# A change to a kernel

A Trainium2 kernel in Tile. Each change is traced through the code before it is run; then its result is given, and at the end why.

## The inputs

From the reference program:

~~~python
D_MODEL = 1024
BATCH = 1
SEQ = 2048
DEPTH = 1
DN_HEADS = 4
DN_HEAD_DIM = 128
DN_WIDTH = DN_HEADS * DN_HEAD_DIM
DN_QKV_WIDTH = 3 * DN_WIDTH
DN_CONV = 4
DN_CHUNK = 64
SWA_HEADS = 8
SWA_KV_HEADS = 2
SWA_HEAD_DIM = 64
SWA_GROUP = SWA_HEADS // SWA_KV_HEADS
SWA_WIDTH = SWA_HEADS * SWA_HEAD_DIM
SWA_KV_WIDTH = SWA_KV_HEADS * SWA_HEAD_DIM
WINDOW = 128
SWA_BLOCK = 128
REL_BUCKETS = 32
REL_MAX_DIST = 128
N_BRANCHES = 2
D_FF = ((8 * D_MODEL // 3 + 255) // 256) * 256
D_IN = DN_QKV_WIDTH + DN_WIDTH + 2 * DN_HEADS + SWA_WIDTH + 2 * SWA_KV_WIDTH + N_BRANCHES * D_MODEL
EPS = 1e-6
kernel_name = "hybrid_gdn_swa_gated_merge"
_drawn_inputs = setup_inputs
def setup_inputs(seed: int = 0) -> dict:
    key = jax.random.key(seed)
    ks = jax.random.split(key, 20)
    f32 = jnp.float32
    L = DEPTH
    def nrm(k, shape, scale):
        return jax.random.normal(k, shape, f32) * scale
    dt = jnp.exp(jax.random.uniform(ks[5], (L, DN_HEADS), f32, math.log(1e-3), math.log(1e-1)))
    return {
        "x": nrm(ks[0], (BATCH, SEQ, D_MODEL), 1.0),
        "attn_norm": 1.0 + nrm(ks[1], (L, D_MODEL), 0.02),
        "w_in": nrm(ks[2], (L, D_MODEL, D_IN), D_MODEL ** -0.5),
        "dn_conv": nrm(ks[3], (L, DN_CONV, DN_QKV_WIDTH), DN_CONV ** -0.5),
        "dn_a_log": jnp.log(jax.random.uniform(ks[4], (L, DN_HEADS), f32, 1.0, 16.0)),
        "dn_dt_bias": dt + jnp.log(-jnp.expm1(-dt)),
        "dn_out_norm": 1.0 + nrm(ks[6], (L, DN_HEAD_DIM), 0.02),
        "swa_q_norm": 1.0 + nrm(ks[7], (L, SWA_HEAD_DIM), 0.02),
        "swa_k_norm": 1.0 + nrm(ks[8], (L, SWA_HEAD_DIM), 0.02),
        "swa_sinks": nrm(ks[9], (L, SWA_HEADS), 0.5),
        "rel_bias": nrm(ks[10], (REL_BUCKETS, SWA_HEADS), 0.1),
        "w_branch_dn": nrm(ks[11], (L, DN_WIDTH, D_MODEL), DN_WIDTH ** -0.5),
        "w_branch_swa": nrm(ks[12], (L, SWA_WIDTH, D_MODEL), SWA_WIDTH ** -0.5),
        "w_out": nrm(ks[13], (L, D_MODEL, D_MODEL), D_MODEL ** -0.5),
        "ffn_norm": 1.0 + nrm(ks[14], (L, D_MODEL), 0.02),
        "w_gate": nrm(ks[15], (L, D_MODEL, D_FF), D_MODEL ** -0.5),
        "w_up": nrm(ks[16], (L, D_MODEL, D_FF), D_MODEL ** -0.5),
        "w_down": nrm(ks[17], (L, D_FF, D_MODEL), D_FF ** -0.5),
    }
def setup_inputs(seed=0):
    import zlib
    import numpy as np
    out = dict(_drawn_inputs(seed))
    spreads = {}
    factors = {'attn_norm': 4.384,
     'dn_out_norm': 8.0,
     'swa_q_norm': 8.0,
     'swa_k_norm': 8.0,
     'swa_sinks': 200.0,
     'rel_bias': 24.277,
     'ffn_norm': 13.859}
    for name, (base, spread) in spreads.items():
        noise = np.random.default_rng([zlib.crc32(name.encode()), seed]).standard_normal(out[name].shape)
        drawn = base * np.exp(spread * noise) if base else spread * noise
        out[name] = __import__('jax').numpy.asarray(drawn.astype(out[name].dtype))
    for name, factor in factors.items():
        out[name] = (out[name] * factor).astype(out[name].dtype)
    return out
~~~

## The kernel

This version passes the check below. Parts that the changes do not touch are left out, as marked.

~~~python
from contextlib import ExitStack
import numpy as np
import concourse.bass as bass
import concourse.tile as tile
from concourse import mybir
from concourse._compat import with_exitstack
F32 = mybir.dt.float32
F32R = mybir.dt.float32r
I32 = mybir.dt.int32
AF = mybir.ActivationFunctionType
ALU = mybir.AluOpType
AX = mybir.AxisListType
P = 128
S = 2048
D = 1024
KT = D // P
TB = 512
NT = TB // P
NB = S // TB
NH = 4
NQ = 8
DH = 64
DFF = 2816
NF = DFF // P
FSPLIT = (4, 4, 4, 4, 6)
NU = 63
# ... lines 27 to 41 stand in the diff
    + [("wo", hf, u) for hf in range(2) for u in range(4)]
# ... lines 43 to 51 stand in the diff
        self.cp = pool("const", 1)
        self.tp = pool("tiny", 2)
        self.wp = pool("w", 3)
# ... lines 55 to 62 stand in the diff
        return self.up.tile([P] + list(shape), dt, name=name, tag="u")
    def d(self, shape, dt=F32, name="d"):
        return self.dp.tile([P] + list(shape), dt, name=name, tag="d")
    def pair(self, name):
        return [self.u([TB], F32R, name=name) for _ in range(2)]
    def tiny(self, shape, name, bufs=2):
        return self.tp.tile([P] + list(shape), F32, name=name, tag=name, bufs=bufs)
# ... lines 70 to 78 stand in the diff
        nc.sync.dma_start(out=raw[:, :n], in_=src)
        hl = []
        for j in range(2):
            hi = self.wp.tile([P, 528], F32R, name="whi", tag="whi", bufs=HB)
            lo = self.wp.tile([P, 528], F32R, name="wlo", tag="wlo", bufs=HB)
# ... lines 84 to 86 left out
            eng = nc.gpsimd if self.pool_subs and self.nsub % self.pool_subs == 0 else nc.vector
# ... lines 88 to 93 left out
        mm(ps, lh, rh, start=first, stop=False)
        mm(ps, lh, rl, start=False, stop=False)
        mm(ps, ll, rh, start=False, stop=last)
    def chan_gemm(self, ps, w, acts, k0=0):
# ... lines 98 to 127 stand in the diff
                    return
# ... lines 129 to 142 stand in the diff
        v.tensor_scalar(out=yi, in0=xi, scalar1=1, scalar2=None, op0=ALU.logical_shift_right)
        v.tensor_scalar(out=yi, in0=yi, scalar1=-1.0, scalar2=float(0x5F3759DF), op0=ALU.mult, op1=ALU.add)
        for _ in range(3):
            v.tensor_tensor(out=t, in0=y, in1=y, op=ALU.mult)
            v.scalar_tensor_tensor(out=t, in0=t, scalar=-0.5, in1=x, op0=ALU.mult, op1=ALU.mult)
            v.scalar_tensor_tensor(out=y, in0=t, scalar=1.5, in1=y, op0=ALU.add, op1=ALU.mult)
    def setup(self):
        nc, cp = self.nc, self.cp
        self.c = cp.tile([P, NCST], F32, name="cst_sb")
        nc.scalar.dma_start(out=self.c, in_=self.cst)
# ... lines 153 to 162 stand in the diff
        self.og = cp.tile([P, 1], F32, name="og")
        self.qkg = cp.tile([P, 2], F32, name="qkg")
        self.hp = cp.tile([P, 2, NH], F32, name="hp")
        self.snk = cp.tile([P, NQ], F32, name="snk")
# ... lines 167 to 179 left out
        nc.vector.tensor_scalar(out=self.nea, in0=self.nea, scalar1=-1.0, scalar2=None, op0=ALU.mult)
        self.ccar = cp.tile([P, 12, 3], F32, name="ccar")
        nc.vector.memset(self.ccar, 0.0)
# ... lines 183 to 220 stand in the diff
            ps = self.aux()
            for t in range(NT):
                nc.tensor.transpose(ps[:, t * P:(t + 1) * P], xns[t][k // 4][:, (k % 4) * P:(k % 4 + 1) * P], self.ident)
            h = self.pair("h")
            g = gain[:, k:k + 1]
# ... lines 226 to 256 stand in the diff
        r.ready = r.scales = False
        accs = [self.acc() for _ in range(NT)]
        for half in range(2):
            w = self.weights(("skv", half), 4)
            for j in range(2):
                for t in range(NT):
# ... lines 263 to 272 stand in the diff
        vt = self.u([NT, P], name="vt")
        ba = self.tiny([NT, 8], "ba")
        for t in range(NT):
# ... lines 276 to 282 stand in the diff
        v.tensor_reduce(out=st[:, 0], in_=ksq.rearrange("p t a d -> p (t a) d"), axis=AX.X, op=ALU.add)
        v.tensor_scalar(out=st[:, 0], in0=st[:, 0], scalar1=1.0 / DH, scalar2=EPS, op0=ALU.mult, op1=ALU.add)
        self.rsqrt(st[:, 1], st[:, 0], st[:, 2])
        kns = []
        for a in range(2):
            kn = self.u([NT, 2, DH], name="kn")
            rs = st[:, 1].rearrange("p (t a) -> p t a", a=2)[:, :, a].unsqueeze(2).broadcast_to([P, NT, DH])
# ... lines 290 to 296 stand in the diff
            for t in range(NT):
                nc.tensor.transpose(ps[:, t * P:(t + 1) * P], kns[a][:, t].rearrange("p e d -> p (e d)"), self.ident)
            kh, kl = self.pair("kt")
            nc.scalar.activation(kh, ps, AF.Copy)
# ... lines 301 to 307 stand in the diff
        nc.scalar.activation(be, ba[:, :, 0:4], AF.Tanh, scale=0.5)
        v.tensor_scalar(out=be, in0=be, scalar1=0.5, scalar2=0.5, op0=ALU.mult, op1=ALU.add)
        w = self.tiny([4, NT, NH], "spw")
        xa, uu, zz, rr = (w[:, i] for i in range(4))
# ... lines 312 to 323 left out
        v.scalar_tensor_tensor(out=rr, in0=xa, scalar=0.0, in1=rr, op0=ALU.max, op1=ALU.add)
        g = self.tiny([NH, NT], "g")
        v.tensor_tensor(out=g, in0=rr.rearrange("p t h -> p h t"),
# ... lines 327 to 333 stand in the diff
        nc.tensor.matmul(ps[:, 16:32], self.sl, gf, start=True, stop=True)
        eg = self.tiny([4, NH, NT], "eg")
        egf = eg.rearrange("p a h t -> p a (h t)")
# ... lines 337 to 345 stand in the diff
            w = self.weights(("sq", u), 2)
            for t in range(NT):
# ... lines 348 to 358 stand in the diff
        st = self.tiny([3, NT * NQ], "qst")
        for t in range(NT):
            nc.scalar.activation(qt[t].rearrange("p h d -> p (h d)"), accs[t], AF.Copy)
            qs = self.u([NQ, DH], name="qs")
            nc.scalar.activation(qs, qt[t], AF.Square)
            v.tensor_reduce(out=st[:, 0, t * NQ:(t + 1) * NQ], in_=qs, axis=AX.X, op=ALU.add)
        v.tensor_scalar(out=st[:, 0], in0=st[:, 0], scalar1=1.0 / DH, scalar2=EPS, op0=ALU.mult, op1=ALU.add)
        self.rsqrt(st[:, 1], st[:, 0], st[:, 2])
# ... lines 367 to 381 stand in the diff
        first = b == 0 and t == 0
        qT = [self.u([4, P], F32R, name="qT") for _ in range(2)]
        ps = self.aux().rearrange("p (h q) -> p h q", h=4)
        for hp in range(4):
            nc.tensor.transpose(ps[:, hp], qn[:, 2 * hp:2 * hp + 2].rearrange("p a d -> p (a d)"), self.ident)
        half = (slice(0, 64), slice(64, 128))
        for e in range(2):
            x, y = half[e], half[1 - e]
# ... lines 390 to 396 stand in the diff
        for a in range(2):
            st = self.tiny([4, 4], "ast", bufs=4)
            sts.append(st)
            for e in range(2):
                ps = self.aux().rearrange("p (h k) -> p h k", h=2)
# ... lines 402 to 410 stand in the diff
                for i in range(2):
                    h = 2 * i + e
                    v.tensor_tensor_reduce(out=L[:, i, cs], in0=ps[:, i, cs], in1=self.bias[:, a * 4 + h, cs],
                                           op0=ALU.add, op1=ALU.max, scale=1.0, scalar=-3e38,
                                           accum_out=st[:, 0, h:h + 1])
            mx, den, nm, es = (st[:, i] for i in range(4))
# ... lines 417 to 421 left out
            for h in range(4):
                L = Ls[a][h % 2][:, h // 2, cs]
                nc.scalar.activation(L, L, AF.Exp, bias=nm[:, h:h + 1], accum_out=den[:, h:h + 1])
            v.tensor_tensor(out=den, in0=den, in1=es, op=ALU.add)
# ... lines 426 to 462 stand in the diff
        r.st = self.tiny([10, NT], "dst", bufs=6)
        r.s2, r.gz, r.ready = [], None, False
        for ty in range(3):
            w = self.weights(("dn", hd, ty), 8)
# ... lines 467 to 473 stand in the diff
        st = r.st
        xr = self.d([TB + 4], name="xr")
        gp.tensor_copy(out=xr[:, 0:3], in_=self.ccar[:, ch])
        nc.scalar.activation(xr[:, 3:3 + TB], ps, AF.Copy)
        gp.tensor_copy(out=self.ccar[:, ch], in_=xr[:, TB:TB + 3])
        cv = self.u([TB], name="cv")
        nc.scalar.activation(cv, ps, AF.Copy, scale=self.cw[:, ch, 3:4])
        for j in range(3):
            v.scalar_tensor_tensor(out=cv, in0=xr[:, j:j + TB], scalar=self.cw[:, ch, j:j + 1],
                                   in1=cv, op0=ALU.mult, op1=ALU.add)
        th = self.d([TB], name="th")
        nc.scalar.activation(th, cv, AF.Tanh, scale=0.5)
# ... lines 486 to 492 stand in the diff
        pv = ps.rearrange("p (c d) -> p c d", c=NT)
        if ty < 2:
            jk = self.d([NT, P], name="jk")
            for c in range(NT):
                nc.scalar.activation(jk[:, c], pv[:, c], AF.Square, accum_out=st[:, ty, c:c + 1])
        if ty == 1:
# ... lines 499 to 509 left out
            v.tensor_tensor(out=r.kd, in0=pv, in1=st[:, 5].unsqueeze(2).broadcast_to([P, NT, P]), op=ALU.mult)
        if ty == 2:
# ... lines 512 to 518 stand in the diff
        ps = self.acc()
        yield from self.chan_gemm(ps, w, hs)
        gz = self.u([TB], name="gz")
# ... lines 522 to 531 stand in the diff
        st = r.st
        q2, k2 = r.s2
# ... lines 534 to 545 stand in the diff
        B = self.u([NT, P], name="B")
        QE = self.u([NT, P], name="QE")
        pss = [self.aux(), self.aux()]
        for ps, src in ((pss[0], k2), (pss[1], q2)):
# ... lines 550 to 557 left out
        rr = self.tiny([NT, 16], "rr")
# ... lines 559 to 567 left out
        be = []
        for q in range(2):
            e = self.bp.tile([P, NT, 16, 16], F32R, name="be", tag="be", bufs=2)
            (gp, v)[q].tensor_tensor(out=e, in0=bch[:, q].unsqueeze(2).broadcast_to([P, NT, 16, 16]),
                                     in1=self.i16.unsqueeze(1).unsqueeze(3).broadcast_to([P, NT, 16, 16]), op=ALU.mult)
            be.append(e)
# ... lines 574 to 584 stand in the diff
            sl = slice(2 * c2, 2 * c2 + 2)
            for q in range(2):
                nc.tensor.matmul(ps, self.blk, be[q][:, sl], start=q == 0, stop=q == 1)
            nc.scalar.activation(bb[:, sl].rearrange("p c a b -> p (c a b)"), ps, AF.Copy)
        for k in range(15):
            n = 15 - k
            v.tensor_tensor(out=tmp[:, :, 0:n], in0=bb[:, :, k, k + 1:], in1=rr[:, :, k:k + 1].broadcast_to([P, NT, n]),
# ... lines 592 to 625 stand in the diff
            cs = slice(c * P, (c + 1) * P)
            ps = self.aux().rearrange("p (a n) -> p a n", a=4)
            nc.tensor.matmul(ps[:, 0], k2[:, cs], S_, start=True, stop=True)
            nc.tensor.matmul(ps[:, 1], q2[:, cs], S_, start=True, stop=True)
# ... lines 630 to 648 stand in the diff
        v.tensor_tensor(out=st[:, 6], in0=st[:, 6], in1=st[:, 0], op=ALU.mult)
        v.tensor_scalar(out=st[:, 6], in0=st[:, 6], scalar1=EPS, scalar2=None, op0=ALU.add)
# ... lines 651 to 680 stand in the diff
        if m % 2 == 0:
            self.wbr = self.weights(("br", 0, m // 2), 8)
        ps = self.acc()
        yield from self.chan_gemm(ps, self.wbr, ydn, k0=4 * (m % 2))
# ... lines 685 to 690 left out
    def tok_gemm(self, key, acts, consume):
        n = len(acts)
        for half in range(2):
            accs = [self.acc() for _ in range(NT)]
            for u in range(n // 2):
                w = self.weights(key + (half, u), 2)
                for t in range(NT):
# ... lines 698 to 704 stand in the diff
        nc, v = self.nc, self.nc.vector
        w = self.weights(("up", f, 0), 8)
        pg = self.acc()
        yield from self.chan_gemm(pg, w, hs)
        th = self.u([TB], name="th")
        nc.scalar.activation(th, pg, AF.Tanh, scale=0.5)
# ... lines 711 to 719 left out
    def split(self, f, name="sp"):
        hl = self.pair(name)
        self.nc.scalar.activation(hl[0], f, AF.Copy)
# ... lines 723 to 772 stand in the diff
            h2 = []
# ... lines 774 to 780 stand in the diff
                for _ in range(nf):
                    acts.append((yield from self.ffn_up(h2, f)))
# ... lines 783 to 789 left out
                yield from self.tok_gemm(("down", part), acts, addf)
GATES_AT = 2
@with_exitstack
# ... lines 793 to 799 stand in the diff
    j = np.arange(P)[:, None]
# ... lines 801 to 807 stand in the diff
    flip = (i == P - 1 - j).astype(np.float32)
    dist = 255 - np.arange(384)
    n = np.maximum(dist, 0)
# ... lines 811 to 818 left out
def layout(inputs):
# ... lines 820 to 848 left out
    cst, flip, oh = shape_consts()
# ... lines 850 to 863 left out
def kernel(**inputs):
# ... lines 865 to 868 left out
    arrays, args = {}, {}
    host = layout(inputs)
    for name in _ORDER:
        a = np.ascontiguousarray(host[name])
        arrays[f"in_{name}"] = a
        args[name] = nc.dram_tensor(f"in_{name}", a.shape, mybir.dt.from_np(a.dtype), kind="ExternalInput").ap()
# ... lines 875 to 879 left out
~~~

## The check

Each version is built for the chip and then run in the instruction-level simulator with its race detector on. The run must end, and the outputs must be finite and agree with the reference within bounds. A version can fail by a data race, a semaphore race, a deadlock, NaN or inf, wrong values, a read of memory that it has not written, or a refusal by the build. The simulator fills memory that was never written with NaN and refuses most reads of bytes that still belong to an earlier tile. Tile gives a tile its slot at its first write; tiles of one tag take their slots in the order in which the code first writes them, while other ready work may be reordered; a deadlock over slots is found when the kernel is built.

## Change 1, to the kernel above

~~~diff
--- before.py
+++ after.py
@@ -27,15 +27,16 @@
 ND = 6
 HB = 4
 PSUB = 2
-LF = 1.2
+LF = 1.4
+MANUAL = 1
+LANES = 2
 LC = 200
 PRIO = 300
 EPS = 1e-6
 NEG = -1e30
-C_ID, C_SL, C_U, C_BS, C_M16, C_M32, C_M64 = range(7)
-C_BLK = 7
-C_I16 = 8 * P
-NCST = 8 * P + 16
+C_ID, C_SL, C_U, C_BS, C_M16, C_M32, C_BLK = range(7)
+C_I16 = 7 * P
+NCST = 7 * P + 16
 KEYS = (
     [("dn", h, ty) for h in range(NH) for ty in range(4)] + [("sq", u) for u in range(4)]
     + [("g", m, a) for m in range(KT) for a in range(2)] + [("br", a, j) for a in range(2) for j in range(KT // 2)]
@@ -43,9 +44,60 @@
     + [("up", f, a) for f in range(NF) for a in range(2)]
     + [("down", part, hf, u) for part in range(len(FSPLIT)) for hf in range(2) for u in range(FSPLIT[part] // 2)])
 UNITS = {k: i for i, k in enumerate(KEYS)}
+HOP = 220
+SLACK = 50
+class Estimate:
+    def __init__(self):
+        self.now = 0.0
+        self.done = 0.0
+        self.free = {}
+        self.ready = {}
+        self.banks = {}
+        self.seq = 0
+    def bank(self):
+        return min(self.banks.values())[1] + HOP if len(self.banks) == 8 else 0.0
+    def note(self, eng, name, args, kw):
+        aps = [(k, a) for k, a in list(enumerate(args)) + list(kw.items()) if hasattr(a, "tensor")]
+        outs = [a for k, a in aps if k in ("out", "accum_out", 0) and (k or "out" not in kw)]
+        ins = [a for k, a in aps if not any(a is o for o in outs)]
+        n = max(int(np.prod([d[1] for d in list(a.ap)[1:]])) for _, a in aps)
+        start = max([self.now, self.free.get(eng, 0.0)] + [self.ready.get(a.tensor.name, 0.0) + HOP for a in ins])
+        if eng == "tensor":
+            n = int(np.prod([d[1] for d in list(outs[0].ap)[1:]]))
+            f32 = any(a.dtype == F32 for a in ins)
+            end = start + max(n / 2.4 * (1 if not f32 else 2 if name == "transpose" else 4), 107 if f32 or n > 64 else 53)
+            self.now = end
+        else:
+            end = start + {"vector": 70 + n / 0.96, "scalar": 160 + n / 1.4, "gpsimd": 100 + n * 2.2}[eng]
+            self.free[eng] = end
+            self.done = max(self.done, end)
+        for a in outs:
+            self.ready[a.tensor.name] = end
+        for a in outs + ins:
+            if a.tensor.name in self.banks or eng == "tensor" and a is outs[0]:
+                self.seq += 1
+                self.banks[a.tensor.name] = (self.seq, end)
+                if len(self.banks) > 8:
+                    self.banks.pop(min(self.banks, key=lambda k: self.banks[k][0]))
+class Noted:
+    def __init__(self, obj, est, name=None):
+        self.obj, self.est, self.name = obj, est, name
+    def __getattr__(self, k):
+        f = getattr(self.obj, k)
+        if self.name is None:
+            return Noted(f, self.est, k) if k in ("vector", "scalar", "gpsimd", "tensor") else f
+        if k == "dma_start":
+            return f
+        def call(*args, **kw):
+            r = f(*args, **kw)
+            self.est.note(self.name, k, args, kw)
+            return r
+        return call
 class Emitter:
     def __init__(self, ctx, tc, ins, out, nblocks):
-        self.tc, self.nc, self.out = tc, tc.nc, out
+        self.tc, self.raw, self.out = tc, tc.nc, out
+        self.est = Estimate()
+        self.nc = Noted(tc.nc, self.est)
         self.__dict__.update(ins)
         self.nblocks = nblocks
         pool = lambda name, bufs, **kw: ctx.enter_context(tc.tile_pool(name=name, bufs=bufs, **kw))
@@ -55,8 +107,7 @@
         self.up = pool("u", NU)
         self.dp = pool("d", ND)
         self.bp = pool("b", 1)
-        self.pacc = pool("acc", 4, space=bass.MemoryType.PSUM)
-        self.paux = pool("aux", 4, space=bass.MemoryType.PSUM)
+        self.pacc = pool("acc", 8, space=bass.MemoryType.PSUM)
         self.nsub = 0
         self.pool_subs = 0
     def u(self, shape, dt=F32, name="u"):
@@ -70,9 +121,9 @@
     def acc(self):
         return self.pacc.tile([P, TB], F32, name="acc", tag="acc")
     def aux(self):
-        return self.paux.tile([P, TB], F32, name="aux", tag="aux")
+        return self.pacc.tile([P, TB], F32, name="aux", tag="acc")
     def weights(self, key, a):
-        nc = self.nc
+        nc = self.raw
         n = a * 264 if key[0] == "skv" else 1024
         src = self.w_skv[key[1]] if key[0] == "skv" else self.w_all[UNITS[key]]
         raw = self.wp.tile([P, 1056], F32, name="wraw", tag="wraw")
@@ -98,30 +149,28 @@
         n = len(acts)
         for k, a in enumerate(acts):
             self.mm3(ps, *w(k0 + k), a[0], a[1], k == 0, k == n - 1)
-            yield 648, 0
+            yield 0
     def tok_mm(self, ps, a, ts, wk, first, last):
         mm = self.nc.tensor.matmul
         mm(ps, a[0][:, ts], wk[0], start=first, stop=False)
         mm(ps, a[1][:, ts], wk[0], start=False, stop=False)
         mm(ps, a[0][:, ts], wk[1], start=False, stop=last)
     def spawn(self, gen):
-        self.sides.append([gen, self.now])
+        self.sides.append([gen, self.est.now])
     def drive(self, dense):
-        self.now = 0.0
+        est = self.est
+        est.now = 0.0
         while True:
-            side = next((x for x in self.sides if x[1] <= self.now), None)
+            side = next((x for x in self.sides if x[1] <= est.now), None)
+            if side is not None and est.bank() > est.now:
+                side = None
             if side is None and dense is not None:
-                step = next(dense, None)
-                if step is None:
+                step = next(dense, 1)
+                if step == 1:
                     dense = None
-                elif callable(step[1]):
-                    if not step[1]():
-                        wait, dense = (step[1], dense), None
-                        while not wait[0]():
-                            self.side_step(min(self.sides, key=lambda x: x[1]))
-                        dense = wait[1]
-                else:
-                    self.now += step[0]
+                elif callable(step):
+                    while not step():
+                        self.side_step(min(self.sides, key=lambda x: x[1]))
                 continue
             if side is None:
                 if not self.sides:
@@ -129,14 +178,17 @@
                 side = min(self.sides, key=lambda x: x[1])
             self.side_step(side)
     def side_step(self, side):
-        self.now = max(self.now, side[1])
+        est = self.est
+        est.now = max(est.now, side[1], est.bank())
+        est.done = 0.0
         with self.tc.high_priority(PRIO):
-            step = next(side[0], None)
-        if step is None:
+            step = next(side[0], self)
+        if step is self:
             self.sides.remove(side)
-            return
-        self.now += step[0]
-        side[1] = self.now + (step[1] * LF + LC if step[1] else 0)
+        elif isinstance(step, (int, float)):
+            side[1] = est.now + step
+        else:
+            side[1] = (est.done if step is None else max(est.ready[t.tensor.name] for t in step)) + HOP + SLACK
     def rsqrt(self, y, x, t):
         v = self.nc.vector
         yi, xi = y.bitcast(I32), x.bitcast(I32)
@@ -153,10 +205,12 @@
         cm = lambda i: self.c[:, i * P:(i + 1) * P]
         self.ident = cm(C_ID)
         self.sl, self.um, self.bs = cm(C_SL), cm(C_U), cm(C_BS)
-        self.mlev = [cm(C_M16), cm(C_M32), cm(C_M64)]
+        self.mlev = [cm(C_M16), cm(C_M32)]
         self.i16 = self.c[:, C_I16:C_I16 + 16]
         self.blk = cp.tile([P, P], F32R, name="blk")
         nc.scalar.activation(self.blk, cm(C_BLK), AF.Copy)
+        self.slr = cp.tile([P, P], F32R, name="slr")
+        nc.scalar.activation(self.slr, self.sl, AF.Copy)
         self.g1 = cp.tile([P, KT], F32, name="g1")
         self.g2 = cp.tile([P, KT], F32, name="g2")
         self.cw = cp.tile([P, 12, 4], F32, name="cw")
@@ -183,38 +237,47 @@
         self.state = cp.tile([P, NH, P], F32, name="state")
         nc.vector.memset(self.state, 0.0)
         self.kcar = cp.tile([P, 2, 2, P], F32R, name="kcar")
-        self.vcar = cp.tile([P, P], F32, name="vcar")
+        self.vcar = cp.tile([P, 2, P], F32R, name="vcar")
+        self.bias = cp.tile([P, NQ, 2 * P], F32, name="bias")
+    def band_bias(self):
+        nc = self.nc
         rb = self.u([8], name="rb")
         nc.scalar.dma_start(out=rb[0:33, :], in_=self.rel_bias)
         oh = self.u([384], name="oh")
         nc.scalar.dma_start(out=oh[0:33, :], in_=self.onehot)
+        anti = self.u([P], name="anti")
+        nc.scalar.dma_start(out=anti, in_=self.flip)
+        yield 8000
         ps = self.aux()
         nc.tensor.matmul(ps[0:8, 0:384], rb[0:33, :], oh[0:33, :], start=True, stop=True)
         tab = self.u([384], name="tab")
         nc.vector.tensor_copy(out=tab[0:8, :], in_=ps[0:8, 0:384])
-        anti = self.u([P], name="anti")
-        nc.scalar.dma_start(out=anti, in_=self.flip)
-        self.bias = cp.tile([P, NQ, 2 * P], F32, name="bias")
         bt = [self.u([2, 2 * P], name="bt") for _ in range(4)]
         for h in range(NQ):
             row = tab[h:h + 1, :]
             src = bass.AP(tensor=row.tensor, offset=row.offset, ap=[list(row.ap[0]), [1, P], [1, 2 * P]])
             nc.scalar.dma_start(out=bt[h // 2][:, h % 2, :], in_=src)
+        yield 0
+        yield 14000
         for i in range(4):
             ps = self.aux()
             nc.tensor.matmul(ps, anti, bt[i], start=True, stop=True)
             nc.scalar.activation(self.bias[:, 2 * i:2 * i + 2, :], ps, AF.Copy)
-    def norm_stats(self, xs, xns, t, nm):
+            yield 0
+        self.bias_ready = True
+    def norm_stats(self, xs, xns, nm):
         nc, v = self.nc, self.nc.vector
-        st = self.tiny([4], nm, bufs=4)
+        st = self.tiny([4, NT], nm)
+        for t in range(NT):
+            for hf in range(2):
+                jk = self.u([TB], name="jk")
+                nc.scalar.activation(jk, xs[t][hf], AF.Square, accum_out=st[:, hf, t:t + 1])
+        v.tensor_tensor(out=st[:, 0], in0=st[:, 0], in1=st[:, 1], op=ALU.add)
+        v.tensor_scalar(out=st[:, 0], in0=st[:, 0], scalar1=1.0 / D, scalar2=EPS, op0=ALU.mult, op1=ALU.add)
+        self.rsqrt(st[:, 1], st[:, 0], st[:, 2])
         for hf in range(2):
-            jk = self.u([TB], name="jk")
-            nc.scalar.activation(jk, xs[t][hf], AF.Square, accum_out=st[:, hf:hf + 1])
-        v.tensor_tensor(out=st[:, 0:1], in0=st[:, 0:1], in1=st[:, 1:2], op=ALU.add)
-        v.tensor_scalar(out=st[:, 0:1], in0=st[:, 0:1], scalar1=1.0 / D, scalar2=EPS, op0=ALU.mult, op1=ALU.add)
-        self.rsqrt(st[:, 1:2], st[:, 0:1], st[:, 2:3])
-        for hf in range(2):
-            v.tensor_scalar(out=xns[t][hf], in0=xs[t][hf], scalar1=st[:, 1:2], scalar2=None, op0=ALU.mult)
+            for t in range(NT):
+                v.tensor_scalar(out=xns[t][hf], in0=xs[t][hf], scalar1=st[:, 1, t:t + 1], scalar2=None, op0=ALU.mult)
     def norm_T(self, xns, gain, hs):
         nc = self.nc
         for k in range(KT):
@@ -226,31 +289,28 @@
             nc.scalar.activation(h[0], ps, AF.Copy, scale=g)
             nc.vector.scalar_tensor_tensor(out=h[1], in0=ps, scalar=g, in1=h[0], op0=ALU.mult, op1=ALU.subtract)
             hs.append(h)
-            yield 430, 500
-    def load_x(self, b):
-        xs = []
+            yield 0
+    def load_x(self, b, xs, wait, eng):
         for t in range(NT):
             r = slice(b * TB + t * P, b * TB + (t + 1) * P)
             xt = [self.u([TB], name="x") for _ in range(2)]
             for hf in range(2):
-                self.nc.scalar.dma_start(out=xt[hf], in_=self.x[r, hf * TB:(hf + 1) * TB])
+                eng.dma_start(out=xt[hf], in_=self.x[r, hf * TB:(hf + 1) * TB])
             xs.append(xt)
-        return xs
+            yield wait
     def norm1(self, b, hs):
-        xs = self.load_x(b)
-        yield 0, 3000
-        for t in range(NT):
-            self.norm_stats(xs, xs, t, "st1")
-        yield 0, 6000
+        xs = []
+        yield from self.load_x(b, xs, 2500 if b else 100, self.nc.scalar if b else self.nc.sync)
+        self.norm_stats(xs, xs, "st1")
+        yield
         yield from self.norm_T(xs, self.g1, hs)
-        yield 0, 1000
+        yield
     def norm2(self, x1, hs):
         xns = [[self.u([TB], name="xn") for _ in range(2)] for _ in range(NT)]
-        for t in range(NT):
-            self.norm_stats(x1, xns, t, "st2")
-        yield 0, 6500
+        self.norm_stats(x1, xns, "st2")
+        yield
         yield from self.norm_T(xns, self.g2, hs)
-        yield 0, 1000
+        yield
     def skv(self, b, hs):
         nc, v = self.nc, self.nc.vector
         r = type("R", (), {})()
@@ -263,10 +323,10 @@
                     for k in range(2 * j, 2 * j + 2):
                         self.tok_mm(accs[t][:, 0:264], hs[half * 4 + k], slice(t * P, (t + 1) * P), w(k),
                                     half == 0 and k == 0, half == 1 and k == 3)
-                        yield 340, 0
+                        yield 0
         self.kvn = r
         self.spawn(self.skv_post(r, accs))
-        yield 0, 0
+        yield 0
     def skv_post(self, r, accs):
         nc, v = self.nc, self.nc.vector
         kr = self.u([NT, 2, DH], name="kr")
@@ -276,7 +336,13 @@
             nc.scalar.activation(ba[:, t], accs[t][:, 256:264], AF.Copy)
             nc.scalar.activation(kr[:, t].rearrange("p a d -> p (a d)"), accs[t][:, 0:128], AF.Copy)
             v.tensor_copy(out=vt[:, t], in_=accs[t][:, 128:256])
-        r.vt = vt
+        r.vv = []
+        for a in range(2):
+            x = self.u([NT, 2, DH], F32R, name="vv")
+            va = vt[:, :, a * DH:(a + 1) * DH]
+            nc.scalar.activation(x[:, :, a], va, AF.Copy)
+            v.tensor_tensor(out=x[:, :, 1 - a], in0=va, in1=x[:, :, a], op=ALU.subtract)
+            r.vv.append(x.rearrange("p t e d -> p t (e d)"))
         ksq = self.u([NT, 2, DH], name="ksq")
         nc.scalar.activation(ksq, kr, AF.Square)
         st = self.tiny([3, NT * 2], "kst")
@@ -290,7 +356,7 @@
             for d in range(2):
                 v.tensor_tensor(out=kn[:, :, d], in0=kr[:, :, a], in1=rs, op=ALU.mult)
             kns.append(kn)
-        yield 0, 7500
+        yield
         r.kth, r.ktl = [], []
         for a in range(2):
             ps = self.aux()
@@ -301,7 +367,7 @@
             v.tensor_tensor(out=kl, in0=ps, in1=kh, op=ALU.subtract)
             r.kth.append(kh)
             r.ktl.append(kl)
-            yield 430, 1500 if a else 0
+            yield 0
         r.ready = True
         N16 = [P, NT, NH]
         be = self.tiny([NT, NH], "be")
@@ -327,7 +393,7 @@
                         in1=self.nea.unsqueeze(2).broadcast_to([P, NH, NT]), op=ALU.mult)
         bt = self.tiny([NH, NT], "beta")
         v.tensor_copy(out=bt, in_=be.rearrange("p t h -> p h t"))
-        yield 0, 7000
+        yield
         ps = self.aux()
         gf = g.rearrange("p h t -> p (h t)")
         nc.tensor.matmul(ps[:, 0:16], self.um, gf, start=True, stop=True)
@@ -337,9 +403,12 @@
         nc.scalar.activation(egf[:, 0:2], ps[:, 0:32].rearrange("p (a n) -> p a n", a=2), AF.Exp)
         v.tensor_tensor(out=egf[:, 2], in0=egf[:, 0], in1=egf[:, 1], op=ALU.mult)
         v.tensor_scalar(out=egf[:, 3], in0=egf[:, 0], scalar1=-1.0, scalar2=None, op0=ALU.mult)
-        r.g, r.beta, r.eg = g, bt, eg
+        gs = self.tp.tile([P, 2, NH, NT], F32R, name="gs", tag="gs")
+        v.tensor_copy(out=gs[:, 0], in_=g)
+        v.tensor_tensor(out=gs[:, 1], in0=g, in1=gs[:, 0], op=ALU.subtract)
+        r.g, r.beta, r.eg = gs, bt, eg
         r.scales = True
-        yield 430, 0
+        yield 0
     def sq(self, b, hs):
         accs = [self.acc() for _ in range(NT)]
         for u in range(4):
@@ -348,11 +417,11 @@
                 for k in range(2):
                     self.tok_mm(accs[t], hs[u * 2 + k], slice(t * P, (t + 1) * P), w(k),
                                 u == 0 and k == 0, u == 3 and k == 1)
-                    yield 648, 0
+                    yield 0
         self.yswn = [self.u([TB], name="ysw") for _ in range(4)]
         self.swa_done = False
         self.spawn(self.swa(b, self.kvn, accs, self.yswn))
-        yield 0, 0
+        yield 0
     def swa(self, b, kv, accs, ys):
         nc, v, gp = self.nc, self.nc.vector, self.nc.gpsimd
         qt = [self.u([NQ, DH], name="qr") for _ in range(NT)]
@@ -367,15 +436,15 @@
         for t in range(NT):
             rs = st[:, 1, t * NQ:(t + 1) * NQ].unsqueeze(2).broadcast_to([P, NQ, DH])
             v.tensor_tensor(out=qt[t], in0=qt[t], in1=rs, op=ALU.mult)
-        yield 0, 11000
-        while not kv.ready:
-            yield 0, 1000
+        yield
+        while not (kv.ready and self.bias_ready):
+            yield 1000
         for t in range(NT):
             yield from self.swa_tile(b, t, kv, qt[t], ys)
         for a in range(2):
             gp.tensor_copy(out=self.kcar[:, 0, a], in_=kv.kth[a][:, 3 * P:])
             gp.tensor_copy(out=self.kcar[:, 1, a], in_=kv.ktl[a][:, 3 * P:])
-        gp.tensor_copy(out=self.vcar, in_=kv.vt[:, 3])
+            gp.tensor_copy(out=self.vcar[:, a], in_=kv.vv[a][:, 3])
         self.swa_done = True
     def swa_tile(self, b, t, kv, qn, ys):
         nc, v = self.nc, self.nc.vector
@@ -390,7 +459,7 @@
             nc.scalar.activation(qT[e][x], ps[x], AF.Copy, scale=self.qg[x])
             v.scalar_tensor_tensor(out=qT[e][y], in0=ps[x], scalar=self.qg[x], in1=qT[e][x],
                                    op0=ALU.mult, op1=ALU.subtract)
-        yield 430, 2800
+        yield
         blocks = [1] if first else [0, 1]
         cs = slice(P, 2 * P) if first else slice(0, 2 * P)
         Ls, sts, pts = [[], []], [], []
@@ -402,9 +471,8 @@
                 L = self.u([2, 2 * P], name="L")
                 Ls[a].append(L)
                 for i in range(2):
-                    for kb in blocks:
-                        o = ps[:, i, kb * P:(kb + 1) * P]
-                        kh, kl = self.keys(kv, t, kb, a)
+                    for ks, kh, kl in self.keys(b, kv, t, a):
+                        o = ps[:, i, ks]
                         q, x = qT[e][:, a * 2 + i], half[e]
                         nc.tensor.matmul(o, q, kh, start=True, stop=False)
                         nc.tensor.matmul(o, q[x], kl[x], start=False, stop=True)
@@ -426,37 +494,41 @@
             v.reciprocal(out=den, in_=den)
             for h in range(4):
                 L = Ls[a][h % 2][:, h // 2, cs]
-                v.tensor_scalar(out=L, in0=L, scalar1=den[:, h:h + 1], scalar2=None, op0=ALU.mult)
-            yield 880, 1500 if a == 0 else 4500
+                if h % 2:
+                    nc.scalar.activation(L, L, AF.Copy, scale=den[:, h:h + 1])
+                else:
+                    v.tensor_scalar(out=L, in0=L, scalar1=den[:, h:h + 1], scalar2=None, op0=ALU.mult)
+            yield None if a else 0
         for a in range(2):
             pT = {}
             for kb in blocks:
-                pT[kb] = self.u([4 * P], name="pT")
+                pT[kb] = self.pair("pT")
                 ps = self.aux()
                 for h in range(4):
                     nc.tensor.transpose(ps[:, h * P:(h + 1) * P], Ls[a][h % 2][:, h // 2, kb * P:(kb + 1) * P],
                                         self.ident)
-                if kb:
-                    nc.scalar.activation(pT[kb], ps, AF.Copy)
-                else:
-                    v.tensor_copy(out=pT[kb], in_=ps)
+                nc.scalar.activation(pT[kb][0], ps, AF.Copy)
+                v.tensor_tensor(out=pT[kb][1], in0=ps, in1=pT[kb][0], op=ALU.subtract)
             pts.append(pT)
-            yield 860, 1500
-        ps = self.aux()
-        for kb in blocks:
-            for a in range(2):
-                vv = self.vcar if (kb == 0 and t == 0) else kv.vt[:, t - 1 + kb]
-                nc.tensor.matmul(ps[a * 64:(a + 1) * 64], vv[:, a * DH:(a + 1) * DH], pts[a][kb],
-                                 start=kb == blocks[0], stop=kb == 1)
-        for g in range(4):
-            (nc.scalar.copy if g % 2 else v.tensor_copy)(out=ys[g][:, t * P:(t + 1) * P], in_=ps[:, g * P:(g + 1) * P])
-        yield 1930, 0
-    def keys(self, kv, t, kb, a):
-        j = t - 1 + kb
-        if j < 0:
-            return self.kcar[:, 0, a], self.kcar[:, 1, a]
-        ks = slice(j * P, (j + 1) * P)
-        return kv.kth[a][:, ks], kv.ktl[a][:, ks]
+            yield None if a else 0
+        for a in range(2):
+            ps = self.aux()
+            for kb in blocks:
+                vv = self.vcar[:, a] if (kb == 0 and t == 0) else kv.vv[a][:, t - 1 + kb]
+                for e in range(2):
+                    nc.tensor.matmul(ps, vv, pts[a][kb][e], start=kb == blocks[0] and e == 0, stop=kb == 1 and e == 1)
+            lo = self.u([4 * P], name="yl")
+            nc.scalar.activation(lo[half[a]], ps[half[1 - a]], AF.Copy)
+            for g in range(4):
+                v.tensor_tensor(out=ys[g][half[a], t * P:(t + 1) * P], in0=ps[half[a], g * P:(g + 1) * P],
+                                in1=lo[half[a], g * P:(g + 1) * P], op=ALU.add)
+            yield 0
+    def keys(self, b, kv, t, a):
+        if t:
+            ks = slice((t - 1) * P, (t + 1) * P)
+            return [(slice(0, 2 * P), kv.kth[a][:, ks], kv.ktl[a][:, ks])]
+        own = (slice(P, 2 * P), kv.kth[a][:, 0:P], kv.ktl[a][:, 0:P])
+        return ([(slice(0, P), self.kcar[:, 0, a], self.kcar[:, 1, a])] if b else []) + [own]
     def dn_proj(self, hs, hd):
         r = type("R", (), {})()
         self.dn[hd] = r
@@ -467,7 +539,7 @@
             ps = self.acc()
             yield from self.chan_gemm(ps, w, hs)
             self.spawn(self.dn_post(r, hd, ty, ps))
-            yield 0, 0
+            yield 0
     def dn_post(self, r, hd, ty, ps):
         nc, v, gp = self.nc, self.nc.vector, self.nc.gpsimd
         ch = hd * 3 + ty
@@ -486,7 +558,7 @@
         v.scalar_tensor_tensor(out=cv, in0=th, scalar=1.0, in1=cv, op0=ALU.add, op1=ALU.mult)
         if ty < 2:
             r.s2.append(cv)
-        yield 0, 5500
+        yield
         ps = self.aux()
         for c in range(NT):
             nc.tensor.transpose(ps[:, c * P:(c + 1) * P], cv[:, c * P:(c + 1) * P], self.ident)
@@ -512,7 +584,7 @@
             r.vb = self.u([NT, P], name="vb")
             v.tensor_tensor(out=r.vb, in0=pv, in1=st[:, 4].unsqueeze(2).broadcast_to([P, NT, P]), op=ALU.mult)
             r.ready = True
-        yield 430, 0
+        yield 0
     def dn_z(self, hs, hd):
         nc, v = self.nc, self.nc.vector
         w = self.weights(("dn", hd, 3), 8)
@@ -522,10 +594,10 @@
         nc.scalar.activation(gz, ps, AF.Tanh, scale=0.5)
         v.scalar_tensor_tensor(out=gz, in0=gz, scalar=1.0, in1=ps, op0=ALU.add, op1=ALU.mult)
         self.dn[hd].gz = gz
-    def dn_cores(self, dn, ys):
-        for hd in range(NH):
+    def dn_cores(self, dn, ys, lane):
+        for hd in range(lane, NH, LANES):
             while hd not in dn or not dn[hd].ready:
-                yield 0, 500
+                yield 500
             yield from self.dn_core(hd, dn[hd], ys)
     def dn_core(self, hd, r, ys):
         nc, v, gp = self.nc, self.nc.vector, self.nc.gpsimd
@@ -534,12 +606,14 @@
         eg = self.kv.eg[:, :, hd]
         bc4 = lambda m: m.unsqueeze(1).broadcast_to([P, NT, P])
         flat = lambda z: z.rearrange("p c n -> p (c n)")
-        gu = self.u([NT, P], name="gu")
-        gp.tensor_tensor(out=gu, in0=bc4(self.um),
-                         in1=self.kv.g[:, hd].unsqueeze(2).broadcast_to([P, NT, P]), op=ALU.mult)
-        yield 0, 1300
+        gu = [self.u([NT, P], F32R, name="gu") for _ in range(2)]
+        for e in range(2):
+            gp.tensor_tensor(out=gu[e], in0=bc4(self.um),
+                             in1=self.kv.g[:, e, hd].unsqueeze(2).broadcast_to([P, NT, P]), op=ALU.mult)
+        yield
         ps = self.aux()
-        nc.tensor.matmul(ps, self.sl, gu, start=True, stop=True)
+        for e in range(2):
+            nc.tensor.matmul(ps, self.slr, gu[e], start=e == 0, stop=e == 1)
         em = self.u([NT, P], name="em")
         nc.scalar.activation(flat(em), ps, AF.Exp)
         gp.tensor_tensor(out=em, in0=em, in1=bc4(self.um), op=ALU.mult)
@@ -574,11 +648,11 @@
         for c in range(NT):
             decayed(QE, pss[1], c)
         bls = []
-        for lev in range(3):
+        for lev in range(2):
             bl = self.u([NT, P], name="bl")
             gp.tensor_tensor(out=bl, in0=B, in1=bc4(self.mlev[lev]), op=ALU.mult)
             bls.append(bl)
-        yield 2600, 5500
+        yield be
         bb = self.bp.tile([P, NT, 16, 16], F32, name="bb", tag="bb", bufs=1)
         for c2 in range(2):
             ps = self.aux()
@@ -592,34 +666,48 @@
                             op=ALU.mult)
             v.tensor_tensor(out=rr[:, :, k + 1:], in0=rr[:, :, k + 1:], in1=tmp[:, :, 0:n], op=ALU.subtract)
         R = self.u([NT, P], name="R")
-        T = self.u([NT, P], name="T")
         v.tensor_tensor(out=R.rearrange("p c (a b) -> p c a b", a=8),
                         in0=rr.unsqueeze(2).broadcast_to([P, NT, 8, 16]),
                         in1=self.blk.bitcast(F32).rearrange("p (a b) -> p a b", a=8).unsqueeze(1).broadcast_to([P, NT, 8, 16]),
                         op=ALU.mult)
-        yield 864, 8800
-        ps = self.aux()
-        for c in range(NT):
-            nc.tensor.transpose(ps[:, c * P:(c + 1) * P], R[:, c], self.ident)
-        nc.scalar.activation(flat(T), ps, AF.Copy)
-        yield 430, 1100
-        for lev in range(3):
-            W = self.u([NT, P], name="W")
+        yield
+        for lev in range(2):
+            ps = self.aux()
+            for c in range(NT):
+                nc.tensor.transpose(ps[:, c * P:(c + 1) * P], R[:, c], self.ident)
+            T = self.u([NT, P], name="T")
+            nc.scalar.activation(flat(T), ps, AF.Copy)
+            yield
             ps = self.aux()
             for c in range(NT):
                 nc.tensor.matmul(ps[:, c * P:(c + 1) * P], bls[lev][:, c], T[:, c], start=True, stop=True)
+            W = self.u([NT, P], name="W")
             nc.scalar.activation(flat(W), ps, AF.Copy)
-            yield 872, 1100
-            if lev < 2:
-                pt = self.aux()
-                for c in range(NT):
-                    nc.tensor.matmul(pt[:, c * P:(c + 1) * P], R[:, c], W[:, c], start=True, stop=True)
-                v.tensor_tensor(out=flat(T), in0=flat(T), in1=pt, op=ALU.subtract)
-            pr = self.aux()
+            yield
+            ps = self.aux()
             for c in range(NT):
-                nc.tensor.matmul(pr[:, c * P:(c + 1) * P], W[:, c], R[:, c], start=True, stop=True)
-            v.tensor_tensor(out=flat(R), in0=flat(R), in1=pr, op=ALU.subtract)
-            yield (1744, 300) if lev < 2 else (872, 1100)
+                nc.tensor.matmul(ps[:, c * P:(c + 1) * P], W[:, c], R[:, c], start=True, stop=True)
+            v.tensor_tensor(out=flat(R), in0=flat(R), in1=ps, op=ALU.subtract)
+            yield
+        h0, h1 = slice(0, 64), slice(64, P)
+        quarter = lambda: self.aux().rearrange("p (c n) -> p c n", c=NT)[:, :, 0:64]
+        ps = quarter()
+        for c in range(NT):
+            nc.tensor.transpose(ps[h0, c], R[h0, c, h0], self.ident[h0, h0])
+        T = self.u([NT, 64], name="T")
+        nc.scalar.activation(T[h0], ps[h0], AF.Copy)
+        yield
+        ps = quarter()
+        for c in range(NT):
+            nc.tensor.matmul(ps[h1, c], B[h0, c, h1], T[h0, c], start=True, stop=True)
+        W = self.u([NT, 64], name="W")
+        nc.scalar.activation(W[h1], ps[h1], AF.Copy)
+        yield
+        ps = quarter()
+        for c in range(NT):
+            nc.tensor.matmul(ps[h0, c], W[h1, c], R[h1, c, h1], start=True, stop=True)
+        nc.scalar.activation(R[h0, :, h1], ps[h0], AF.Copy, scale=-1.0)
+        yield
         O = self.u([NT, P], name="O")
         S_ = self.state[:, hd]
         for c in range(NT):
@@ -630,19 +718,19 @@
             v.scalar_tensor_tensor(out=r.vb[:, c], in0=ps[:, 0], scalar=eg[:, 3, c:c + 1],
                                    in1=r.vb[:, c], op0=ALU.mult, op1=ALU.add)
             nc.scalar.activation(O[:, c], ps[:, 1], AF.Copy, scale=eg[:, 0, c:c + 1])
-            yield 436, 750
+            yield
             pw = self.aux()
             nc.tensor.matmul(pw[:, 0:P], R[:, c], r.vb[:, c], start=True, stop=True)
             w = self.tp.tile([P, P], F32, name="wv", tag="wv", bufs=4)
             nc.scalar.activation(w, pw[:, 0:P], AF.Copy)
-            yield 218, 750
+            yield
             pn = self.aux().rearrange("p (a n) -> p a n", a=4)
             nc.tensor.matmul(pn[:, 0], r.kd[:, c], w, start=True, stop=True)
             nc.tensor.matmul(pn[:, 1], QE[:, c], w, start=True, stop=True)
             v.scalar_tensor_tensor(out=S_, in0=S_, scalar=eg[:, 2, c:c + 1], in1=pn[:, 0],
                                    op0=ALU.mult, op1=ALU.add)
             v.tensor_tensor(out=O[:, c], in0=O[:, c], in1=pn[:, 1], op=ALU.add)
-            yield 436, 750
+            yield
         jk = self.u([NT, P], name="jk")
         for c in range(NT):
             nc.scalar.activation(jk[:, c], O[:, c], AF.Square, accum_out=st[:, 6, c:c + 1])
@@ -651,30 +739,32 @@
         self.rsqrt(st[:, 7], st[:, 6], st[:, 8])
         v.tensor_tensor(out=st[:, 7], in0=st[:, 7], in1=st[:, 2], op=ALU.mult)
         v.tensor_tensor(out=O, in0=O, in1=st[:, 7].unsqueeze(2).broadcast_to([P, NT, P]), op=ALU.mult)
-        yield 0, 5500
+        yield
         while r.gz is None:
-            yield 0, 1000
+            yield 1000
         ps = self.aux()
         for c in range(NT):
             nc.tensor.transpose(ps[:, c * P:(c + 1) * P], O[:, c], self.ident)
         yf = r.gz
         v.scalar_tensor_tensor(out=yf, in0=ps, scalar=self.og, in1=r.gz, op0=ALU.mult, op1=ALU.mult)
         ys[hd] = self.split(yf, "ydn")
-        yield 430, 0
-    def gates(self, hs, ysw, m):
-        nc, v = self.nc, self.nc.vector
+        yield 0
+    def gates(self, hs, m):
+        nc = self.nc
         G = [self.u([TB], name="G") for _ in range(2)]
         for a in range(2):
             w = self.weights(("g", m, a), 8)
             ps = self.acc()
             yield from self.chan_gemm(ps, w, hs)
             nc.scalar.activation(G[a], ps, AF.Tanh, scale=0.5)
+        self.G[m] = G
+    def branch(self, ysw, m):
+        G = self.G[m]
         if m % 2 == 0:
             self.wbr = self.weights(("br", 1, m // 2), 8)
         ps = self.acc()
         yield from self.chan_gemm(ps, self.wbr, ysw, k0=4 * (m % 2))
-        v.scalar_tensor_tensor(out=G[1], in0=G[1], scalar=1.0, in1=ps, op0=ALU.add, op1=ALU.mult)
-        self.G[m] = G
+        self.nc.vector.scalar_tensor_tensor(out=G[1], in0=G[1], scalar=1.0, in1=ps, op0=ALU.add, op1=ALU.mult)
     def merge(self, ydn, m):
         nc, v = self.nc, self.nc.vector
         G = self.G.pop(m)
@@ -698,7 +788,7 @@
                     for k in range(2):
                         self.tok_mm(accs[t], acts[u * 2 + k], slice(t * P, (t + 1) * P), w(k),
                                     u == 0 and k == 0, u == n // 2 - 1 and k == 1)
-                        yield 648, 0
+                        yield 0
             for t in range(NT):
                 consume(half, t, accs[t])
     def ffn_up(self, hs, f):
@@ -723,50 +813,65 @@
         self.nc.vector.tensor_tensor(out=hl[1], in0=f, in1=hl[0], op=ALU.subtract)
         return hl
     def window_start(self, b, hs):
-        yield 0, lambda: len(hs) == KT
+        yield lambda: len(hs) == KT
         yield from self.skv(b, hs)
         yield from self.sq(b, hs)
     def mixer(self, b, hs):
         self.dn, self.G, self.mt = {}, {}, {}
         kv = self.kv = self.kvn
         ydn = {}
-        yield 0, lambda: kv.scales
+        yield lambda: kv.scales
         yield from self.dn_proj(hs, 0)
-        self.spawn(self.dn_cores(self.dn, ydn))
-        yield 0, 0
+        for lane in range(LANES):
+            self.spawn(self.dn_cores(self.dn, ydn, lane))
+        yield 0
         yield from self.dn_proj(hs, 1)
         yield from self.dn_z(hs, 0)
-        yield 0, lambda: self.swa_done
-        ysw = [self.split(f) for f in self.yswn]
-        del self.yswn
         m = 0
         for hd in range(2, NH):
             for _ in range(GATES_AT):
-                yield from self.gates(hs, ysw, m)
+                yield from self.gates(hs, m)
                 m += 1
             yield from self.dn_proj(hs, hd)
             yield from self.dn_z(hs, hd - 1)
         yield from self.dn_z(hs, NH - 1)
-        while m < KT:
-            yield from self.gates(hs, ysw, m)
-            m += 1
-        yield 0, lambda: len(ydn) == NH
+        ysw = None
+        while m < KT or ysw is None:
+            if m == KT:
+                yield lambda: self.swa_done
+            if self.swa_done and ysw is None and m >= KT - 1:
+                ysw = [self.split(f) for f in self.yswn]
+                del self.yswn
+            if m < KT:
+                yield from self.gates(hs, m)
+                m += 1
+        for m in range(KT):
+            yield from self.branch(ysw, m)
+        del ysw
+        if b + 1 < self.nblocks:
+            nxt = []
+            self.spawn(self.norm1(b + 1, nxt))
+        else:
+            nxt = None
+        yield lambda: len(ydn) == NH
         yd = [ydn[h] for h in range(NH)]
         for m in range(KT):
             yield from self.merge(yd, m)
+        return nxt
     def program(self):
         nc, v = self.nc, self.nc.vector
         hs = []
+        self.bias_ready = False
         self.spawn(self.norm1(0, hs))
+        self.spawn(self.band_bias())
         yield from self.window_start(0, hs)
         for b in range(self.nblocks):
             self.pool_subs = PSUB
-            yield from self.mixer(b, hs)
+            hs = yield from self.mixer(b, hs)
             more = b + 1 < self.nblocks
-            x1 = self.load_x(b)
-            hs = []
-            if more:
-                self.spawn(self.norm1(b + 1, hs))
+            x1 = []
+            self.spawn(self.load_x(b, x1, 4000, nc.scalar))
+            yield lambda: len(x1) == NT
             def addx(half, t, ps):
                 v.tensor_tensor(out=x1[t][half], in0=x1[t][half], in1=ps, op=ALU.add)
             yield from self.tok_gemm(("wo",), [self.mt.pop(m) for m in range(KT)], addx)
@@ -774,7 +879,7 @@
             self.spawn(self.norm2(x1, h2))
             if more:
                 yield from self.window_start(b + 1, hs)
-            yield 0, lambda: len(h2) == KT
+            yield lambda: len(h2) == KT
             f = 0
             for part, nf in enumerate(FSPLIT):
                 acts = []
@@ -793,7 +898,7 @@
 def layer(ctx: ExitStack, tc: tile.TileContext, ins, out, nblocks=NB):
     e = Emitter(ctx, tc, ins, out, nblocks)
     e.setup()
-    with tc.manual_schedule(engines={mybir.EngineType.PE}):
+    with (tc.manual_schedule(engines={mybir.EngineType.PE}) if MANUAL else tc.high_priority(0)):
         e.sides = []
         e.drive(e.program())
 def shape_consts():
@@ -801,7 +906,7 @@
     i = np.arange(P)[None, :]
     blk = (i // 16) == (j // 16)
     mats = [i == j, j > i, j <= i, blk & (j < i)]
-    for b in (16, 32, 64):
+    for b in (16, 32):
         mats.append((i // (2 * b) == j // (2 * b)) & ((j // b) % 2 == 0) & ((i // b) % 2 == 1))
     mats.append(blk)
     cst = np.concatenate([m.astype(np.float32) for m in mats] + [(j % 16 == np.arange(16)[None, :]).astype(np.float32)], axis=1)
~~~

### Trace

**Step 1. Hunks in order.**
- Constants: C_M64 is dropped, NCST goes from 1040 to 912, and LANES=2 is new. NU stays 63.
- New `Estimate` and `Noted` classes keep a Python-side clock, and the emitter's `self.nc` is now a proxy.
- PSUM: pools acc(4) and aux(4) become one pool of 8 under tag "acc".
- `drive`/`side_step`: the yield protocol is now a number, None, a list of tiles, or a callable.
- setup: adds `slr`, makes `vcar` [P,2,P] F32R, and moves the bias into side `band_bias`.
- norm_stats is batched over t. load_x is a generator.
- skv_post: `vv` pairs replace `vt`, and tiny `gs` is added.
- swa: waits on `bias_ready`; `keys` yields ranges; `pT` becomes a pair; the output is rebuilt through `yl`.
- dn: two lanes, `gu` pair, two mask levels, and a 64-wide last level.
- gates is split into gates and branch. norm1(b+1) is spawned inside the mixer, and x1 is loaded by a side.

**Step 2. Does the proxy alter what is issued?**
`call` runs `f(*args, **kw)` first and then notes it. For `memset(self.ccar, 0.0)`, key 0 is an output because "out" is not in kw, and n exists. In `activation(L, L, ..., accum_out=...)`, L counts only as an output. `dma_start` and `nc.sync` come back raw, and weights use `self.raw`. `yield be` looks up `est.ready` for tiles just written by `tensor_tensor(out=e)`. No instruction changes.

**Step 3. Yield protocol.**
`next(side[0], self)` separates the end from a None step. `yield 0` is an int. Dense yields are 0 or callables, and `next(dense, 1)` compares the result with 1, which no dense step yields. For m == KT, `yield lambda: self.swa_done` returns with the flag true, so the split runs and the loop ends. Closed.

**Step 4. PSUM slots.**
PE is in code order, so a ninth tile whose eight predecessors all lack emitted readers could deadlock, if those readers depend on PE work behind its first write. After skv there are 4 accs without readers, and `skv_post` reads them all before its first yield. sq then has 4 more, read in the first step of `swa`. In window 0, if `skv_post` is put off, dense reaches 8 and stops at `lambda: kv.scales`, which steps sides. Every aux is written and read within one step (`pss` included). A side is held back only while the oldest bank's estimated end plus `HOP` lies ahead. No ninth live bank is found.

**Step 5. Last level of the inverse.**
After two levels R is block diagonal by 64. T[h0] = R00ᵀ. `matmul(ps[h1,c], B[h0,c,h1], T[h0,c])` gives B01ᵀR00ᵀ on partitions 64–127. Then Wᵀ·R11 = R00·B01·R11 lands on h0, and scale −1 writes R01. C_M64 covered exactly that quadrant. Each ps half that is read was written, and operand starts are 0 and 64. The values agree with the old third level.

**Step 6. P·V.**
vv[a] holds hi in columns e=a and lo in e=1−a. With two pT parts, ps[half[a]] is Vhi·P and ps[half[1−a]] is Vlo·P. `lo[half[a]]` is written before it is read. The add has one PSUM input and one SBUF input, both at the same start partition. For b=0, t=0, `blocks=[1]` gives start at e=0 and stop at e=1. `vcar` is read only for kb=0, t=0, b>0, after the copies at the end of the previous swa. Accurate and initialised.

**Step 7. Logits.**
For t>0 one range of 256 columns is written. For t=0, b>0 there are two ranges, from kcar and own. Each accumulation group closes before the next start in that bank, so a cleared bit harms nothing.

**Step 8. Scales and bias.**
`gs` hi+lo times 0/1 masks stays exact, and `slr` is a rounded 0/1 matrix. `bias_ready` is set after the four activations are emitted; dependency tracking orders the reads. Fixed SBUF grows by slr 512 + vcar 512 + gs 256 − cst 512 = 768 bytes, but tiles in left-out lines prevent a total.

**Step 9. Slots of tag "u" (63) while FFN and swa(b+1) overlap.**
Each `u` gets its slot at first write, in code order. During the FFN of window b:
- hs(b+1) 16, needed by the next mixer
- h2 16
- x1 8
- kth/ktl 4
- vv 2 (vt was 1)
- ys 4 once tile 0 has ended

That is 50. In tile t, 3−t of the `qt` tiles remain. In the pT stage, a=0 leaves 4 pT tiles. a=1, kb=0 adds 2 with two L still unread by the kb=1 transposes, giving 8; kb=1 gives 8 pT with L dead. So tile 1 needs 60, tile 2 59, tile 3 58, before any FFN act. Formerly the peak was qT 2 + L 4 = 6 with vt 1, so tile 3 needed 55. With four act pairs that is 55+8 = 63, exactly NU. Now 58+8 = 66.

**Step 10. Can the acts be that many?**
`acts.append(...)` holds one pair per f; `tok_mm` reads a[0] and a[1]. They live until `tok_gemm(("down", part)...)`, after four f. One f is two gemms of 24 × 213 ns, about 10 µs, plus side PE work. A swa tile's estimated chain (qT, eight maxima and exps, the normalising, eight pT evacuations, output) is near 12 µs after a first step near 8 µs. Tile 2's pT stage then falls near 42 µs, with two acts plus `th`: 59+4+1 = 64. Tile 3's falls near 54 µs, with three acts: 58+6+1 = 65. The slot asked for by pT would come free only after the down projection, which needs acts first written later than pT. That is a circular wait over slots.

**Step 11. Two lanes in the mixer at b=0.**
swa(0) runs beside it: hs 16, kv 6, ys 4, pT 8. A core in its levels holds q2, k2, kd, vb, B, QE, two bl, R, T, W and gz, up to 12. Two lanes hold 24, and two gates add 4. The sum is 62, and one more pair (`gu`, G) passes 63. With one lane it was well below. This place is also at the limit; whether it overruns depends on the estimated times.

**Step 12. Weighing.**
Arithmetic, flags, initialisation and PSUM slots close. The demand on tag "u" rose through doubled pT, vv and a second lane while NU stayed 63. The hand counts give 64 to 66 in the FFN overlap, with uncertainty in the estimated timing that sets emission order. The forecast is a slot deadlock found at build. The likeliest alternative is a pass, if swa is emitted faster than counted here.

Verdict before the run: it deadlocks (chance of passing: 45 in 100).

### Result

The version deadlocked.

~~~text
DeadlockException: Deadlock detected!
Tile rr_8319 (needed by I-8321, InstTensorCopy from kernel.py::92) is waiting for a slot of tag 'rr' (without tag= or offset=, a tile's tag is its name) of pool 'tiny' (bufs=2); all of that tag's slots are held by rr_2978, rr_3172.
Tile pT_2205 (needed by I-2212, InstTensorTensor from kernel.py::92) is waiting for a slot of tag 'u' of pool 'u' (bufs=63); all of that tag's slots are held by B_1134, B_1499, G_1191, G_1192, G_1372, G_1373, G_1906, G_1907, G_2018, G_2019, QE_1135, QE_1500, R_1363, R_1763, bl_1535, cv_1043, cv_1626, cv_1693, cv_713, cv_760, cv_968, gz_1188, gz_1903, h_192, h_193, h_201, h_202, h_210, h_211, h_219, h_220, h_228, h_229, h_237, h_238, h_246, h_247, h_255, h_256, kd_1253, kd_1877, kd_891, kt_505, kt_506, kt_514, kt_515, pT_2177, pT_2178, pT_2186, pT_2187, pT_2195, pT_2196, pT_2204, qr_639, vb_130 [cut]
Tile whi_2537 (needed by I-2539, InstActivation from kernel.py::136) is waiting for a slot of tag 'whi' (without tag= or offset=, a tile's tag is its name) of pool 'w' (bufs=4); all of that tag's slots are held by whi_2243, whi_2247, whi_2441, whi_2445.
Tile wraw_2846 (needed by I-2847, InstDMACopy from kernel.py::130) is waiting for a slot of tag 'wraw' (without tag= or offset=, a tile's tag is its name) of pool 'w' (bufs=3); all of that tag's slots are held by wraw_2535, wraw_2655, wraw_2729.
If the tiles on a line above must be live at the same time, raise bufs= for their tag or give some of them another tag.
  line 981, in kernel: with _tile.TileContext(nc) as tc:
~~~

## Trying a fix

Step 11's place, window 0: pT_2205 wants a 64th `u` slot. Without the early `swa_done` wait, eight G and head 2's cv_1626, cv_1693, kd_1877 join seven pT; the list is cut. A repair can shorten pT lifetimes and bound dense run-ahead, in step 10's FFN too.

~~~diff
--- before.py
+++ after.py
@@ -511,6 +511,5 @@
                 v.tensor_tensor(out=pT[kb][1], in0=ps, in1=pT[kb][0], op=ALU.subtract)
             pts.append(pT)
-            yield None if a else 0
-        for a in range(2):
+            yield
             ps = self.aux()
             for kb in blocks:
@@ -833,7 +832,9 @@
                 yield from self.gates(hs, m)
                 m += 1
+            yield lambda: self.swa_done
             yield from self.dn_proj(hs, hd)
             yield from self.dn_z(hs, hd - 1)
         yield from self.dn_z(hs, NH - 1)
+        yield lambda: len(ydn) > 2
         ysw = None
         while m < KT or ysw is None:
@@ -885,4 +886,6 @@
                 acts = []
                 for _ in range(nf):
+                    if len(acts) == 1:
+                        yield lambda: self.swa_done
                     acts.append((yield from self.ffn_up(h2, f)))
                     f += 1
~~~

Consuming each group's pT before the next group cuts the tile peak from eight to six. Window 0 then needs about 61 slots with four G, and the FFN overlap about 62 with one act pair. The third core's wait bounds the remaining gates. Two lanes, pairs and early gates stay. Left-out `u` temporaries, another tag or PSUM order could still fail; NU and the SBUF total do not change. Chance of passing: 70 in 100.

The patched version passed the check.

The run confirms that this deadlock is gone; the patched version was built and simulated, not run on a chip. The patch removes the fault but adds more order than the message shows to be needed. While `swa` runs, the `swa_done` waits let dense work go no further than the first two gates in window 0's mixer and the first act pair in the FFN, whose printed loop had no such wait before the change. `len(ydn) > 2` holds the last four gates until three cores have ended. Neither the waits' need nor step 10's overrun is proven.

## Why change 1 failed

The rule comes from the slot order stated under the check and from `manual_schedule(engines={mybir.EngineType.PE})`: a slot must not wait for a reader that can run only after that slot's own first write. On the PE that is any reader behind an instruction that needs this slot or a later one of the tag. The first group's P·V matmuls came only after the second group's writes and a yield at which other PE work can be emitted; the message does not show which PE instruction stood first. Before the change the early wait, one `dn_core` at a time and single pT tiles kept the demand within `NU`.

On a chip. The build stops while the instructions are being ordered, so no program exists and nothing reaches a chip.

The trace in hindsight. The outcome was right, but step 12 rested it on the wrong place, the FFN overlap of the next window. The stop comes in window 0's mixer, which step 11 left at "also at the limit". Step 9 had one real ingredient, eight pT live at once. Its former peak of six is one too many: the last readers of both `qT` tiles stand ahead of the fourth L's first write, so the most that had to be live was five, as with four L and one pT.

Step 11 is false at "two gates add 4": four gates hold their tiles at the stop. It also omits head 2's projected tiles and the `qr` tile still waiting for its turn. Its "up to 12" per lane is a ceiling; the two lanes held likely 17, both gz included. Step 8's 768 bytes also leave out that `st1` and `st2` go from `[4]` with `bufs=4` to `[4, NT]` with two buffers, which adds 128 bytes before padding and none after it. This has no part in the deadlock.

Step 10's microseconds were a guess, and the failing run stopped before that overlap. The patched version passes it with shorter pT lives and a wait after one act pair, so it does not show whether the FFN would have overrun. The failing result settles that "u" overruns; it does not test steps 4 to 7.

To carry over. When a change doubles a tile, adds a lane or removes a wait but leaves `bufs` alone, count that tag's live tiles at every overlap, the earliest first, including what a removed wait kept apart.
